# A change to a kernel

A Trainium2 kernel in Tile for eight cores. Each change is traced through the code before it is run; then its result is given, and at the end why.

## The inputs

From the reference program:

~~~python
D_MODEL = 2048
BATCH = 1
SEQ = 256
DEPTH = 1
CHUNK = 64
Q_BLOCK = 128
MIX_WIDTH = D_MODEL
MLA_HEADS = 8
MLA_Q_RANK = 512
MLA_KV_RANK = 256
MLA_NOPE_DIM = 128
MLA_ROPE_DIM = 64
MLA_V_DIM = 128
FOX_HEADS = 8
FOX_HEAD_DIM = 128
D_FF = 5632
MACARON_WEIGHT = 0.5
ROPE_THETA = 10000.0
EPS = 1e-6
N_MOD = 9
FOX_WIDTH = FOX_HEADS * FOX_HEAD_DIM
IN_SIZES = (MLA_Q_RANK, MLA_KV_RANK, MLA_ROPE_DIM, FOX_WIDTH, FOX_WIDTH, FOX_WIDTH, FOX_HEADS)
IN_WIDTH = sum(IN_SIZES)
IN_OFFSETS = tuple(int(v) for v in np.cumsum(IN_SIZES)[:-1])
kernel_name = "hybrid_mla_fox_macaron_adaln_block"
_drawn_inputs = setup_float32
def setup_float32(seed: int = 0) -> dict:
    key = jax.random.key(0)
    ks = jax.random.split(key, 32)
    f32 = jnp.float32
    L, D = DEPTH, D_MODEL
    def w(k, shape, fan_in, mult=1.0):
        return jax.random.normal(k, shape, f32) * (mult * fan_in ** -0.5)
    def gain(k, dim):
        return 1.0 + 0.05 * jax.random.normal(k, (L, dim), f32)
    return {
        "x": jax.random.normal(ks[0], (BATCH, SEQ, D), f32),
        "c": jax.random.normal(ks[1], (BATCH, D), f32),
        "w_ada": w(ks[2], (L, D, N_MOD * D), D, 0.5),
        "b_ada": 0.02 * jax.random.normal(ks[3], (L, N_MOD * D), f32),
        "g_ffn1_pre": gain(ks[4], D),
        "g_ffn1_post": gain(ks[5], D),
        "w1_gate": w(ks[6], (L, D, D_FF), D),
        "w1_up": w(ks[7], (L, D, D_FF), D),
        "w1_down": w(ks[8], (L, D_FF, D), D_FF),
        "g_mix_pre": gain(ks[9], D),
        "g_mix_post": gain(ks[10], D),
        "w_in": w(ks[11], (L, D, IN_WIDTH), D),
        "b_forget": jax.random.uniform(ks[12], (L, FOX_HEADS), f32, 1.0, 4.0),
        "g_q_a": gain(ks[13], MLA_Q_RANK),
        "w_uq": w(ks[14], (L, MLA_Q_RANK, MLA_HEADS * (MLA_NOPE_DIM + MLA_ROPE_DIM)), MLA_Q_RANK),
        "g_kv_a": gain(ks[15], MLA_KV_RANK),
        "w_ukv": w(ks[16], (L, MLA_KV_RANK, MLA_HEADS * (MLA_NOPE_DIM + MLA_V_DIM)), MLA_KV_RANK),
        "w_o": w(ks[17], (L, MIX_WIDTH, D), MIX_WIDTH),
        "g_ffn2_pre": gain(ks[18], D),
        "g_ffn2_post": gain(ks[19], D),
        "w2_gate": w(ks[20], (L, D, D_FF), D),
        "w2_up": w(ks[21], (L, D, D_FF), D),
        "w2_down": w(ks[22], (L, D_FF, D), D_FF),
    }
def setup_float32(seed=0):
    import zlib
    import numpy as np
    out = dict(_drawn_inputs(seed))
    spreads = {}
    factors = {'g_ffn1_pre': 5.306,
     'g_ffn1_post': 6.992,
     'g_mix_pre': 3.447,
     'g_mix_post': 3.882,
     'g_q_a': 8.0,
     'g_kv_a': 6.447,
     'g_ffn2_pre': 5.647,
     'g_ffn2_post': 8.0}
    for name, (base, spread) in spreads.items():
        noise = np.random.default_rng([zlib.crc32(name.encode()), seed]).standard_normal(out[name].shape)
        drawn = base * np.exp(spread * noise) if base else spread * noise
        out[name] = __import__('jax').numpy.asarray(drawn.astype(out[name].dtype))
    for name, factor in factors.items():
        out[name] = (out[name] * factor).astype(out[name].dtype)
    return out
def setup_inputs():
    return {k: jnp.asarray(v).astype(jnp.bfloat16) for k, v in setup_float32(0).items()}
~~~

## The kernel

This version passes the check below. Parts that the changes do not touch are left out, as marked.

~~~python
import math
import numpy as np
import ml_dtypes
import concourse.bass as bass
from concourse import mybir
F32 = mybir.dt.float32
BF = mybir.dt.bfloat16
FH = mybir.dt.float16
AF = mybir.ActivationFunctionType
OP = mybir.AluOpType
AX = mybir.AxisListType
P = 128
D = 2048
KD = 16
NF = 6
EPS = 1e-6
AHEAD = 2.35
NEG = -1e30
def input_shard_spec():
    a = ("core_a", "core_b", "hbm")
    spec = {}
    for n in ("w1_gate", "w1_up", "w2_gate", "w2_up"):
        spec[n] = (None, None, a)
    for n in ("w1_down", "w2_down"):
        spec[n] = (None, a, None)
    return spec
def _consts():
    i = np.arange(P)
    ident = np.eye(P)
# ... lines 30 to 44 left out
def _sel():
    e = np.zeros((104, P))
    for i in range(64):
        e[40 + i, i] = 1.0
        e[40 + (i + 32) % 64, 64 + i] = 1.0
    return e.astype(np.float16)
def kernel(tc, ins, outs):
    nc = tc.nc
    out = outs[0]
    G = [list(range(8))]
# ... lines 55 to 58 left out
    with contextlib.ExitStack() as st:
        sb = st.enter_context(tc.sbuf_pool(name="sb", bufs=1))
# ... lines 61 to 64 left out
        py = st.enter_context(tc.psum_pool(name="py", bufs=2))
        ps = st.enter_context(tc.psum_pool(name="ps", bufs=3))
        def T(shape, dt, name):
            return sb.tile(shape, dt, name=name, tag=name)
        def W(shape, dt, name):
            return wk.tile(shape, dt, name=name, tag=name)
        def V(shape, dt, name):
            return w1p.tile(shape, dt, name=name, tag=name)
        nc.scalar.preload_act_table_set("natural_log_exp_and_others")
        epst = T([P, 1], F32, "epst")
        nc.vector.memset(epst[:], EPS)
        def rsqrt(o, i, scale):
            nc.scalar.activation(o, i, AF.Ln, bias=epst[:], scale=scale)
            nc.scalar.activation(o, o, AF.Exp, scale=-0.5)
        def silu_mul(o, g, u, n):
            e = W([P, P], F32, "sg")
            nc.scalar.activation(e[0:n, :], g, AF.Exp, scale=-1.0)
            nc.scalar.activation(e[0:n, :], e[0:n, :], AF.Ln, bias=1.0)
            nc.scalar.activation(e[0:n, :], e[0:n, :], AF.Exp, scale=-1.0)
            nc.vector.tensor_mul(e[0:n, :], e[0:n, :], g)
            nc.vector.tensor_mul(o, e[0:n, :], u)
# ... lines 86 to 97 left out
        def gather(dst, src, pattern):
            s = next(semi)
            i = cc.remote_dma_broadcast_einops(dst, src, remote_sem=s, repeat=pattern)
            cc.wait_inc(s, i, acquire=[dst])
        heavy = []
        gates = []
        tiny = []
        def load(dst, src):
            i = nc.sync.dma_start(out=dst, in_=src)
            n = 2 * int(np.prod(dst.shape))
            us = 0.06 + n * max(1.0, 512 / (2 * dst.shape[-1])) / 360e3
            acc = 0.0
            for j, t in reversed(heavy):
                if acc >= AHEAD:
                    tc.add_manual_dep(i.ins, j.ins.name,
                                      mybir.DependencyInfo(mybir.DependencyClass.Sync, mybir.DependencyReason.DATA), reason="window")
                    break
                acc += t
            for gi in gates:
                tc.add_manual_dep(i.ins, gi.name, mybir.DependencyInfo(mybir.DependencyClass.Sync, mybir.DependencyReason.DATA), reason="gate")
            gates.clear()
            heavy.append((i, us))
            if tiny and len(heavy) > 16:
                tiny.pop(0)()
            return i
        cb = T([P, 3 * P], BF, "cb")
        nc.scalar.dma_start(out=cb[:], in_=cb_d[:, :])
        ident = cb[:, 0:P]
# ... lines 126 to 129 left out
        causalm = cb[:, 2 * P:3 * P]
        onesb_t = T([P, P], BF, "onesb")
        nc.vector.memset(onesb_t[:], 1.0)
        onesb = onesb_t[:]
        o256 = T([P, P], BF, "o256")
        nc.vector.memset(o256[:], 1.0 / 256)
        o512 = T([P, P], BF, "o512")
# ... lines 137 to 139 left out
        onesf = onesf_t[:]
        par = T([112, P], BF, "par")
# ... lines 142 to 147 left out
        x_tok = [wk.tile([P, D], BF, name="xtok", tag="big4") for a in range(2)]
# ... lines 149 to 152 left out
        for n, name in enumerate(names):
            nc.gpsimd.dma_start(out=par[16 + n * 16:32 + n * 16, :], in_=ins[name][0, :].rearrange("(k p) -> k p", p=P))
        def load_ada(j):
            tt = []
            for h in range(2):
                t = wad.tile([P, 8, 256], BF, name="wada", tag="wada")
                tt.append(t)
                for e in range(2):
                    r0 = h * 1024 + e * 512
                    src = ins["w_ada"][0, r0:r0 + 512, bass.ds(pid * 256 + j * D, 256)]
                    load(t[:, e * 4:(e + 1) * 4, :], src.rearrange("(k p) c -> p k c", p=P))
            return tt
        wa = {0: load_ada(0), 1: load_ada(1)}
        nc.sync.dma_start(out=bown[:].rearrange("j c p -> j (c p)"), in_=bv[:, bass.ds(pid * 256, 256)])
        wA = T([P, KD, 768], BF, "wA")
        wB = T([P, KD, 640], BF, "wB")
        wd = T([P, 6, D], BF, "wd")
        nc.gpsimd.memset(wd[64:128, 2, :], 0.0)
        hT = [T([P, 6, P], FH, f"hT{a}") for a in range(2)]
        for a in range(2):
            nc.gpsimd.memset(hT[a][64:128, 2, :], 0.0)
        def load_gu(pre, nm, c0, n, t, off, kp):
            src = ins[f"{pre}_{nm}"][0, :, c0:c0 + n].rearrange("(k p) c -> p k c", p=P)
            for k in range(0, KD, kp):
                load(t[:, k:k + kp, off:off + n], src[:, k:k + kp, :])
        def load_d(pre, g):
            c = slice(g * 512, (g + 1) * 512)
            src = ins[f"{pre}_down"]
            load(wd[:, 0:2, c], src[0, 0:256, c].rearrange("(f p) c -> p f c", p=P))
            load(wd[0:64, 2, c], src[0, 256:320, c])
            load(wd[:, 3:5, c], src[0, 320:576, c].rearrange("(f p) c -> p f c", p=P))
            load(wd[:, 5, c], src[0, 576:704, c])
        def load_ffn(pre, ada=()):
            for pt in (("gate", 0, 320, wA, 0, 4), ("up", 0, 256, wB, 0, 4), ("up", 256, 448, wA, 320, 2), ("gate", 320, 384, wB, 256, 2)):
                load_gu(pre, *pt)
            for g in range(4):
                load_d(pre, g)
            for j in ada:
                wa[j] = load_ada(j)
        xo = T([32, D], BF, "xo")
        for a in range(2):
            nc.sync.dma_start(out=xo[a * 16:(a + 1) * 16, :], in_=ins["x"][0, bass.ds(pid * 16 + a * P, 16), :])
        wfo = T([P, 2, 8], BF, "wfo")
        bf_ = T([1, 2], BF, "bf_")
        gq, gkv = ins["g_q_a"], ins["g_kv_a"]
        cf = T([P, 2 * P], F32, "cf")
        sel = T([104, P], FH, "sel")
        sel_d = nc.inline_tensor(_sel(), name="seld")
        wfv = ins["w_in"][0, bass.ds(pid * 256, 256), 3904:3912].rearrange("(k p) c -> p k c", p=P)
        for d_, s_ in ((wfo[:], wfv), (bf_[0:1, 0:1], ins["b_forget"][0:1, bass.ds(pid, 1)]),
                       (glr[0:4, :], gq[0, 0:416].rearrange("(s p) -> s p", p=104)), (glr[4:5, 0:96], gq[0:1, 416:512]),
                       (glr[4:5, 96:104], gkv[0:1, 0:8]), (glr[5:7, :], gkv[0, 8:216].rearrange("(s p) -> s p", p=104)),
                       (glr[7:8, 0:40], gkv[0:1, 216:256]), (cf[:], cf_d[:, :]), (sel[:], sel_d[:, :])):
            tiny.append(lambda d_=d_, s_=s_: nc.sync.dma_start(out=d_, in_=s_))
        pT_ps = ps.tile([P, 112], BF, name="pT_ps", tag="ps")
        nc.tensor.transpose(pT_ps[:, 0:16], par[0:16, :], ident[0:16, 0:16])
        cond = T([P, 16], FH, "cond")
        ce = T([P, 16], F32, "ce")
        nc.scalar.activation(ce[:], pT_ps[:, 0:16], AF.Exp, scale=-1.0)
        nc.vector.tensor_scalar(out=ce[:], in0=ce[:], scalar1=1.0, scalar2=None, op0=OP.add)
        nc.vector.reciprocal(out=ce[:], in_=ce[:])
        nc.vector.tensor_mul(cond[:], ce[:], pT_ps[:, 0:16])
        pT2 = ps.tile([P, 112], BF, name="pT2", tag="ps")
        nc.tensor.transpose(pT2[:, :], par[:, :], ident[0:112, 0:112])
        gains = T([P, 6, 16], F32, "gains")
        nc.vector.tensor_copy(out=gains[:].rearrange("p a b -> p (a b)"), in_=pT2[:, 16:112])
        badaT = T([P, 9, 2], F32, "badaT")
        def load_bias():
            bT = ps.tile([P, 2, 10], BF, name="bT", tag="ps")
            for c in range(2):
                nc.tensor.transpose(bT[:, c, 0:9], bown[:, c, :], ident[0:9, 0:9])
            nc.vector.tensor_copy(out=badaT[:].rearrange("p j c -> p c j"), in_=bT[:, :, 0:9])
        rope2 = cf[:, :]
        modown = {}
        def modvec(j):
            i = [i for i, v in enumerate(vsets) if j in v][0]
            if i not in modown:
                modown[i] = W([P, 2 * len(vsets[i])], F32, f"modown{i}")
            n = vsets[i].index(j)
            pm = ps.tile([P, 2], F32, name="pm", tag="ps")
            for c in range(2):
                for k in range(KD):
                    nc.tensor.matmul(pm[:, c:c + 1], lhsT=wa[j][k // 8][:, k % 8, c * P:(c + 1) * P],
                                     rhs=cond[:, k:k + 1], start=(k == 0), stop=(k == KD - 1))
            if j == 0:
                load_bias()
            nc.vector.tensor_add(modown[i][:, 2 * n:2 * n + 2], pm[:], badaT[:, j, :])
        def modsend(i):
            gather(modall[i][:], modown[i][:], "R p f -> S p R f")
        def mods(i):
            for j in vsets[i]:
                modvec(j)
            modsend(i)
        def mvec(j):
            for i, vs in enumerate(vsets):
                if j in vs:
                    n = vs.index(j)
                    return modall[i][:, :, 2 * n:2 * n + 2]
        def gain(i):
            return gains[:, i, :].rearrange("p (r c) -> p r c", c=2)
        def make_B(j_sc, gi, name):
            t = T([P, 8, 2], F32, name)
            nc.vector.scalar_tensor_tensor(out=t[:], in0=mvec(j_sc), scalar=1.0, in1=gain(gi), op0=OP.add, op1=OP.mult)
            return t[:].rearrange("p r c -> p (r c)")
        def make_A(j, gi, wgt, name):
            t = T([P, 8, 2], F32, name)
            nc.vector.scalar_tensor_tensor(out=t[:], in0=mvec(j), scalar=float(wgt), in1=gain(gi), op0=OP.mult, op1=OP.mult)
            return t[:].rearrange("p r c -> p (r c)")
        def make_S(j, name):
            t = T([P, 8, 2], F32, name)
            nc.vector.tensor_copy(out=t[:], in_=mvec(j))
            return t[:].rearrange("p r c -> p (r c)")
# ... lines 265 to 267 left out
        for a in range(2):
            ss = W([P, 1], F32, "ss")
            junk = xnT[a][:].rearrange("p k t -> p (k t)").bitcast(BF)
            nc.scalar.activation(junk, x_tok[a][:], AF.Square, accum_out=ss[:])
            rs = W([P, 1], F32, "rs")
            rsqrt(rs[:], ss[:], 1.0 / D)
            dg = W([P, P], FH, "dg")
            nc.vector.tensor_scalar(out=dg[:], in0=ident, scalar1=rs[:], scalar2=None, op0=OP.mult)
            dgs.append(dg)
        def xprep(a, g):
            tp = py.tile([P, 4, P], F32, name="tp", tag="yp")
            for kk in range(4):
                k = g * 4 + kk
                nc.tensor.matmul(tp[:, kk, :], lhsT=x_tok[a][:, k * P:(k + 1) * P], rhs=dgs[a][:], start=True, stop=True)
            if g % 2 == 0:
                nc.scalar.copy(out=xnT[a][:, g * 4:(g + 1) * 4, :], in_=tp[:])
            else:
                nc.vector.tensor_copy(out=xnT[a][:, g * 4:(g + 1) * 4, :], in_=tp[:])
        xT = [T([P, KD, 16], F32, f"xT{a}") for a in range(2)]
        xx = [T([P, 16], F32, f"xx{a}") for a in range(2)]
        def own_x():
            tpo = ps.tile([P, KD, 32], BF, name="tpo", tag="ps")
            for k in range(KD):
                nc.tensor.transpose(tpo[:, k, :], xo[:, k * P:(k + 1) * P], ident[0:32, 0:32])
            for a in range(2):
                nc.vector.tensor_copy(out=xT[a][:], in_=tpo[:, :, a * 16:(a + 1) * 16])
        def colsums(sq, n):
            pst = ps.tile([P, n, 16], F32, name="pst", tag="ps")
            for k in range(KD):
                nc.tensor.matmul(pst[:], lhsT=onesb, rhs=sq[:, :, k, :], start=(k == 0), stop=(k == KD - 1))
            return pst
        def own_xx():
            for a in range(2):
                sq = w1p.tile([P, 1, KD, 16], BF, name="xsq", tag="s3")
                nc.scalar.activation(sq[:, 0, :, :], xT[a][:], AF.Square)
                pst = colsums(sq[:], 1)
                nc.vector.tensor_copy(out=xx[a][:], in_=pst[:, 0, :])
        def warm(n):
            t = py.tile([P, 4, P], F32, name="warm", tag="yp")
            for _ in range(n):
                nc.tensor.matmul(t[:].rearrange("p a b -> p (a b)"), lhsT=ident, rhs=x_tok[0][:, 0:512], start=True, stop=True)
        for g in range(4):
            xprep(0, g)
# ... lines 311 to 328 left out
        def gate_up(f, hk, a):
            t = pg.tile([P, 2, P], F32, name="gu", tag="gu")
            gu_mm(f, hk, t, 0)
            gu_mm(f, hk, t, 1)
            gu_act(f, a, t)
        def gate_up_split(f, hk, a):
            t = pg.tile([P, 2, P], F32, name="gu", tag="gu")
            gu_mm(f, hk, t, 0)
            def rest():
                gu_mm(f, hk, t, 1)
                gu_act(f, a, t)
            return rest
        def gate_up2(hkf):
            tt = [pg.tile([P, 4, P], F32, name="gu2", tag="gu") for _ in range(2)]
            for a in range(2):
                for f in range(2):
                    gu_mm(f, hkf(a), tt[f][:, 2 * a:2 * a + 2, :], 0)
            for f in range(2):
                for a in range(2):
                    gu_mm(f, hkf(a), tt[f][:, 2 * a:2 * a + 2, :], 1)
                for a in range(2):
                    gu_act(f, a, tt[f][:, 2 * a:2 * a + 2, :])
        def gu_mm(f, hk, t, w):
            def mm(u, lf):
                for k in range(KD):
                    nc.tensor.matmul(t[:, u, :], lhsT=lf(k), rhs=hk(k), start=(k == 0), stop=(k == KD - 1))
            if f < 2:
                if w == 0:
                    mm(0, lambda k: wA[:, k, f * P:(f + 1) * P])
                else:
                    mm(1, lambda k: wB[:, k, f * P:(f + 1) * P])
            elif f == 2:
                if w == 0:
                    mm(0, lambda k: wA[:, k, 256:384])
            elif w == 0:
                mm(1, lambda k: wA[:, k, f * P:(f + 1) * P])
            else:
                mm(0, lambda k: wB[:, k, (f - 1) * P:f * P])
        def gu_act(f, a, t):
            if f == 2:
                silu_mul(hT[a][0:64, f, :], t[0:64, 0, :], t[64:128, 0, :], 64)
            else:
                silu_mul(hT[a][:, f, :], t[:, 0, :], t[:, 1, :], P)
        def proj_out(i, a, terms, fill=None, evac=None, step=2):
            ysend = wk.tile([P, 8, KD, 16], FH, name="ysend", tag="big4")
            for g in range(4):
                t = py.tile([P, 4, P], F32, name="yp", tag="yp")
                for jj in range(4):
                    dk = g * 4 + jj
                    for n, (lf, rhs) in enumerate(terms):
                        nc.tensor.matmul(t[:, jj, :], lhsT=lf(dk), rhs=rhs, start=(n == 0), stop=(n == len(terms) - 1))
                src = t[:].rearrange("p k (s t) -> p k s t", s=8)
                dst = ysend[:, :, g * 4:(g + 1) * 4, :].rearrange("p s k t -> p k s t")
                (evac or (nc.scalar.copy if g % 2 == 0 else nc.vector.tensor_copy))(out=dst, in_=src)
                if g % step == step - 1:
                    k0, k1 = (g + 1 - step) * 4, (g + 1) * 4
                    s = next(semi)
                    o = yrecv[i][a][:, :, k0 * 16:k1 * 16]
                    inc = cc.remote_dma_broadcast_einops(o, ysend[:, :, k0:k1, :].rearrange("p s k t -> p s (k t)"),
                                                         remote_sem=s, rearrange="R p S f -> S p R f")
                    cc.wait_inc(s, inc, acquire=[o])
                if fill:
                    fill(g)
            return yrecv[i][a]
        def go(g, n=1):
            for _ in range(n):
                next(g, None)
        def reduce_dve(yr):
            y = w1p.tile([P, KD, 16], F32, name="ysum", tag="xb")
            nc.vector.tensor_reduce(out=y[:].rearrange("p k t -> p (k t)"), in_=yr[:].rearrange("p r f -> p f r"),
                                    axis=AX.X, op=OP.add)
            return y
        def reduce(yr):
            yp = ps.tile([P, KD, 16], F32, name="ysum", tag="ps")
            for h in range(2):
                for r in range(8):
                    nc.tensor.matmul(yp[:, h * 8:(h + 1) * 8, :].rearrange("p k t -> p (k t)"), lhsT=identh,
                                     rhs=yr[:, r, h * 128:(h + 1) * 128], start=(r == 0), stop=(r == 7))
            return yp
        def bk(v):
            return v.unsqueeze(2).to_broadcast([P, KD, 16])
        def bt(v):
            return v.unsqueeze(1).to_broadcast([P, KD, 16])
        def exchange(yr, a, A, B, S, i):
            x, x2 = xT[a], xx[a]
            B = B() if callable(B) else B
            xb = V([P, KD, 16], F32, "xb")
            AB = W([P, KD], F32, "AB")
            nc.vector.tensor_mul(AB[:], A, B)
            nc.vector.tensor_mul(xb[:], x[:], bk(B))
            yield
            y = reduce(yr() if callable(yr) else yr)
            s3 = V([P, 3, KD, 16], BF, "s3")
            t = V([P, KD, 16], F32, "yA")
            tb = V([P, KD, 16], F32, "tb")
            yield
            nc.vector.tensor_mul(t[:], y[:], bk(A))
            nc.scalar.activation(s3[:, 0, :, :], y[:], AF.Square)
            nc.scalar.activation(s3[:, 2, :, :], t[:], AF.Square)
            nc.vector.tensor_mul(s3[:, 1, :, :], x[:], t[:])
            nc.vector.tensor_mul(tb[:], y[:], bk(AB[:]))
            yield
            pst = colsums(s3, 3)
            r = W([P, 16], F32, "r")
            rsqrt(r[:], pst[:, 0, :], 1.0 / D)
            u = W([P, 16], F32, "u")
            nc.vector.tensor_mul(u[:], pst[:, 2, :], r[:])
            nc.vector.scalar_tensor_tensor(out=u[:], in0=pst[:, 1, :], scalar=2.0, in1=u[:], op0=OP.mult, op1=OP.add)
            nc.vector.tensor_mul(u[:], u[:], r[:])
            nc.vector.tensor_add(x2[:], u[:], x2[:])
            r2 = W([P, 16], F32, "r2")
            rsqrt(r2[:], x2[:], 1.0 / D)
            yield
            nc.vector.tensor_mul(tb[:], tb[:], bt(r[:]))
            nc.vector.tensor_add(xb[:], xb[:], tb[:])
            nc.vector.tensor_mul(xb[:], xb[:], bt(r2[:]))
            ho = W([P, KD, 16], FH, "ho")
            nc.vector.tensor_add(ho[:], xb[:], bk(S() if callable(S) else S))
            gather(hall[i][a][:], ho[:].rearrange("p k t -> p (k t)"), "R p f -> S p R f")
            yield
            nc.vector.tensor_mul(t[:], t[:], bt(r[:]))
            nc.vector.tensor_add(x[:], x[:], t[:])
            yield
        def hk_of(i, a):
            v = hall[i][a][:].rearrange("p r (k t) -> p r k t", t=16)
            return lambda k: v[:, :, k, :]
        def down(i, a, fill=None, evac=None, step=2):
            return proj_out(i, a, [((lambda dk, f=f: wd[:, f, dk * P:(dk + 1) * P]), hT[a][:, f, :]) for f in range(6)], fill, evac, step)
        wi = T([P, KD, 512], BF, "wi")
        w_in = ins["w_in"]
        QS = [(s, slice(0, 96 if s == 4 else 104)) for s in range(5)]
        KVS = [(4, slice(96, 104)), (5, slice(0, 104)), (6, slice(0, 104)), (7, slice(0, 40))]
        nc.gpsimd.memset(wi[:, :, 105:128], 0.0)
        gl = T([104, 8], F32, "gl")
        def ld_in(c0, off, n, kp):
            src = w_in[0, :, off].rearrange("(k p) c -> p k c", p=P)
            for k in range(0, KD, kp):
                load(wi[:, k:k + kp, c0:c0 + n], src[:, k:k + kp, :])
        def load_lat():
            ld_in(1, bass.ds(pid * 104, 104), 104, 8)
        def load_fox(n):
            ld_in(128 + n * 128, bass.ds(pid * 128 + 832 + n * 1024, 128), 128, 4)
        wraw_t = []
        def load_up():
            wraw = wad.tile([P, 2048], BF, name="wraw", tag="wada")
            wq = wraw[:, 0:960].rearrange("p (s c) -> p s c", c=192)
            wk_ = wraw[:, 960:1984].rearrange("p (s c) -> p s c", c=256)
            v = ins["w_uq"][0, :, bass.ds(pid * 192, 192)]
            nc.sync.dma_start(out=wq[0:104, 0:4, :], in_=v[0:416].rearrange("(s p) c -> p s c", p=104))
            nc.sync.dma_start(out=wq[0:96, 4, :], in_=v[416:512])
            v = ins["w_ukv"][0, :, bass.ds(pid * 256, 256)]
            nc.sync.dma_start(out=wk_[96:104, 0, :], in_=v[0:8])
            nc.sync.dma_start(out=wk_[0:104, 1:3, :], in_=v[8:216].rearrange("(s p) c -> p s c", p=104))
            nc.sync.dma_start(out=wk_[0:40, 3, :], in_=v[216:256])
            wraw_t.extend([wq, wk_])
        wo = T([P, 2, D], BF, "wo")
        def load_wo():
            for n in range(2):
                for c in range(0, D, 1024):
                    load(wo[:, n, c:c + 1024], ins["w_o"][0, bass.ds(pid * 128 + n * 1024, 128), c:c + 1024])
        wuqt = []
        wkv = T([104, 4, 256], FH, "wkv")
        bsel = T([1, 1], F32, "bsel")
        def prep():
            wq, wk_ = wraw_t
            wuq = sb.tile([104, 5, 256], FH, name="wuq", tag="xnT0")
            wuqt.append(wuq)
            for s, rs in QS:
                nc.vector.tensor_scalar(out=wuq[rs, s, 0:192], in0=wq[rs, s, :], scalar1=gl[rs, s:s + 1], scalar2=None, op0=OP.mult)
            for rs, ss in ((slice(0, 104), slice(0, 4)), (slice(0, 96), slice(4, 5))):
                nc.vector.tensor_copy(out=wuq[rs, ss, 192:224], in_=wuq[rs, ss, 160:192])
                nc.vector.tensor_copy(out=wuq[rs, ss, 224:256], in_=wuq[rs, ss, 128:160])
            for s, rs in KVS:
                nc.vector.tensor_scalar(out=wkv[rs, s - 4, :], in0=wk_[rs, s - 4, :], scalar1=gl[rs, s:s + 1], scalar2=None, op0=OP.mult)
        def prep_g():
            gather(wf[:], wfo[:].rearrange("p k c -> p (k c)"), "R p f -> S p R f")
            tg = ps.tile([104, 8], BF, name="tg", tag="ps")
            nc.tensor.transpose(tg[:], glr[:], ident[0:8, 0:8])
            nc.vector.tensor_copy(out=gl[:], in_=tg[:])
        def prep_f():
            v = wf[:].rearrange("p r (k c) -> p (r k) c", c=8)
            nc.vector.tensor_copy(out=wi[:, :, 0:1], in_=v[:, :, bass.ds(pidv, 1)])
            nc.vector.tensor_copy(out=bsel[:], in_=bf_[0:1, 0:1])
        def h1k(a):
            return lambda k: h1[a][:, k, :]
        load_ffn("w1", (2, 4))
        load_up()
        wa[3] = load_ada(3)
        load_lat()
        for n in (2, 0, 1):
            load_fox(n)
        wa[5] = load_ada(5)
        load_wo()
        wa[7] = load_ada(7)
        wa[6] = load_ada(6)
        H = [h1k(0), h1k(1)]
        for a in range(2):
            for f in range(2):
                gate_up(f, H[a], a)
        for f in range(2, 6):
            gate_up(f, H[0], 0)
        prep_g()
        gate_up(2, H[1], 1)
        yrA = down(0, 0)
        modvec(2)
        modvec(4)
        modsend(1)
        gate_up(3, H[1], 1)
        A1, B2 = make_A(2, 1, 0.5, "A1"), make_B(4, 2, "B2")
        exA = exchange(yrA, 0, A1, B2, lambda: S2, 0)
        go(exA, 3)
        gate_up(4, H[1], 1)
        go(exA)
        modvec(3)
        modsend(2)
        S2 = make_S(3, "S2")
        go(exA)
        gate_up(5, H[1], 1)
        prep_f()
        prep()
        go(exA)
        kfT, vf, kn, kr, vm, lgf, nrow = [], [], [], [], [], [], []
        SCM = 1.0 / math.sqrt(192.0)
        SCF = 1.0 / math.sqrt(128.0)
        def softmax_p(S, n, scale):
            w = n * P
            mx = W([P, 1], F32, "mx")
            nc.vector.reduce_max(out=mx[:], in_=S[:, 0:w], axis=AX.X)
            nm = W([P, 1], F32, "nm")
            nc.vector.tensor_scalar(out=nm[:], in0=mx[:], scalar1=-scale, scalar2=None, op0=OP.mult)
            pr = V([P, 256], F32, "pr")
            sm = W([P, 1], F32, "sm")
            nc.scalar.activation(pr[:, 0:w], S[:, 0:w], AF.Exp, bias=nm[:], scale=scale, accum_out=sm[:])
            rc = W([P, 1], F32, "rc")
            nc.vector.reciprocal(out=rc[:], in_=sm[:])
            pb = W([P, 256], FH, "pb")
            nc.vector.tensor_scalar(out=pb[:, 0:w], in0=pr[:, 0:w], scalar1=rc[:], scalar2=None, op0=OP.mult)
            return pb
        def attend(pb, n, vs):
            pt = ps.tile([P, 2, P], FH, name="pt", tag="ps")
            for b in range(n):
                nc.tensor.transpose(pt[:, b, :], pb[:, b * P:(b + 1) * P], identh)
            pT = V([P, 2, P], FH, "pT")
            nc.vector.tensor_copy(out=pT[:, 0:n, :], in_=pt[:, 0:n, :])
            po = ps.tile([P, P], F32, name="po", tag="ps")
            for b in range(n):
                nc.tensor.matmul(po[:], lhsT=vs[b], rhs=pT[:, b, :], start=(b == 0), stop=(b == n - 1))
            oT = W([P, P], FH, "oT")
            nc.scalar.copy(out=oT[:], in_=po[:])
            return oT
        def mixer_half(a):
            hk = hk_of(0, a)
            def projT(c0, n):
                t = pg.tile([P, 2, P], F32, name="gu", tag="gu")
                for k in range(KD):
                    nc.tensor.matmul(t[0:n, 0, :], lhsT=wi[:, k, c0:c0 + n], rhs=hk(k), start=(k == 0), stop=(k == KD - 1))
                return t
            t = projT(0, 128)
            lat = V([105, P], FH, "lat")
            nc.vector.tensor_copy(out=lat[:], in_=t[0:105, 0, :])
            f96 = slice(0, 1)
            z = V([P, P], F32, "z")
            nc.vector.tensor_scalar(out=z[f96, :], in0=t[f96, 0, :], scalar1=bsel[f96, :], scalar2=None, op0=OP.add)
            gather(latall[a][:], lat[1:105, :], "R p f -> S p R f")
            yield
            t = projT(384, 128)
            vT = V([P, P], FH, "vT")
            nc.vector.tensor_copy(out=vT[:], in_=t[:, 0, :])
            tv = ps.tile([P, P], FH, name="tv", tag="ps")
            nc.tensor.transpose(tv[:], vT[:], identh)
            v = T([P, P], FH, f"vf{a}")
            nc.vector.tensor_copy(out=v[:], in_=tv[:])
            vf.append(v)
            yield
            L = latall[a]
            wuq = wuqt[0]
            sq = V([104, 8, P], BF, "lsq")
            nc.scalar.activation(sq[:, 4:8, :], L[:, 4:8, :], AF.Square)
            nc.vector.tensor_mul(sq[:, 0:4, :], L[:, 0:4, :], L[:, 0:4, :])
            tk = pg.tile([P, 3, P], F32, name="pkv", tag="gu")
            tq = pg.tile([P, 2, P], F32, name="pq", tag="gu")
            pst = ps.tile([P, 2 * P + 1], F32, name="plat", tag="ps")
            nc.tensor.matmul(tk[:, 2, :], lhsT=sel[:], rhs=L[:, 7, :], start=True, stop=True)
            for s, rs in KVS:
                nc.tensor.matmul(tk[:, 0, :], lhsT=wkv[rs, s - 4, 0:P], rhs=L[rs, s, :], start=(s == 4), stop=(s == 7))
            for s, rs in KVS:
                nc.tensor.matmul(tk[:, 1, :], lhsT=L[rs, s, :], rhs=wkv[rs, s - 4, P:2 * P], start=(s == 4), stop=(s == 7))
            for u in range(2):
                for s, rs in QS:
                    nc.tensor.matmul(tq[:, u, :], lhsT=wuq[rs, s, u * P:(u + 1) * P], rhs=L[rs, s, :], start=(s == 0), stop=(s == 4))
            for s, rs in KVS:
                nc.tensor.matmul(pst[:, 0:P], lhsT=o256[rs, :], rhs=sq[rs, s, :], start=(s == 4), stop=(s == 7))
            for s, rs in KVS:
                nc.tensor.matmul(pst[:, 2 * P:2 * P + 1], lhsT=sq[rs, s, :], rhs=o256[rs, 0:1], start=(s == 4), stop=(s == 7))
            for s, rs in QS:
                nc.tensor.matmul(pst[:, P:2 * P], lhsT=o512[rs, :], rhs=sq[rs, s, :], start=(s == 0), stop=(s == 4))
            k1 = w1p.tile([P, P], F32, name="k1", tag="az")
            nc.vector.tensor_mul(k1[:], tk[:, 2, :], rope2[:, a * P:(a + 1) * P])
            kr_ = T([64, P], FH, f"kr{a}")
            nc.vector.tensor_add(kr_[:], k1[0:64, :], k1[64:128, :])
            kr.append(kr_)
            yield
            az = V([P, P], F32, "az")
            nc.scalar.activation(az[f96, :], z[f96, :], AF.Abs)
            nc.scalar.activation(az[f96, :], az[f96, :], AF.Exp, scale=-1.0)
            nc.scalar.activation(az[f96, :], az[f96, :], AF.Ln, bias=1.0)
            nc.vector.scalar_tensor_tensor(out=z[f96, :], in0=z[f96, :], scalar=0.0, in1=az[f96, :], op0=OP.min, op1=OP.subtract)
            nc.vector.tensor_scalar(out=z[f96, :], in0=z[f96, :], scalar1=-math.sqrt(128.0), scalar2=None, op0=OP.mult)
            ncum = T([P, P], F32, f"ncum{a}")
            nc.vector.tensor_tensor_scan(out=ncum[f96, :], data0=onesf[f96, :], data1=z[f96, :],
                                         initial=0.0 if a == 0 else nrow[0][f96, P - 1:P], op0=OP.mult, op1=OP.add)
            nrow.append(ncum)
            t = projT(128, 128)
            qf = V([P, P], FH, "qf")
            nc.scalar.copy(out=qf[:], in_=t[:, 0, :])
            yield
            t = projT(256, 128)
            kf = T([P, P], FH, f"kf{a}")
            nc.scalar.copy(out=kf[:], in_=t[:, 0, :])
            kfT.append(kf)
            Sf = ps.tile([P, 256], F32, name="S", tag="ps")
            for b in range(a + 1):
                o = Sf[:, b * P:(b + 1) * P]
                nc.tensor.matmul(o, lhsT=qf[:], rhs=kfT[b][:], start=True, stop=False)
                if b == a:
                    nc.tensor.matmul(o, lhsT=ident, rhs=causalm, start=False, stop=False)
                nc.tensor.matmul(o, lhsT=onesf[f96, :], rhs=nrow[b][f96, :], start=False, stop=True)
            yield
            r = V([P, 2 * P + 1], F32, "lr")
            rsqrt(r[:], pst[:], 1.0)
            rr = V([P, P], F32, "rr")
            nc.vector.tensor_mul(rr[:], rope2[:, a * P:(a + 1) * P], r[:, P:2 * P])
            k_ = T([P, P], FH, f"kn{a}")
            nc.vector.tensor_mul(k_[:], tk[:, 0, :], r[:, 0:P])
            kn.append(k_)
            v_ = T([P, P], FH, f"vm{a}")
            nc.scalar.activation(v_[:], tk[:, 1, :], AF.Copy, scale=r[:, 2 * P:2 * P + 1])
            vm.append(v_)
            qm = V([P, P], FH, "qm")
            nc.vector.tensor_mul(qm[:], tq[:, 0, :], r[:, P:2 * P])
            rt = V([P, P], F32, "rt")
            nc.vector.tensor_mul(rt[:], tq[:, 1, :], rr[:])
            qr = V([64, P], FH, "qr")
            nc.vector.tensor_add(qr[:], rt[0:64, :], rt[64:128, :])
            yield
            S = ps.tile([P, 256], F32, name="S", tag="ps")
            for b in range(a + 1):
                o = S[:, b * P:(b + 1) * P]
                nc.tensor.matmul(o, lhsT=qm[:], rhs=kn[b][:], start=True, stop=False)
                if b == a:
                    nc.tensor.matmul(o, lhsT=ident, rhs=chunkm, start=False, stop=False)
                nc.tensor.matmul(o, lhsT=qr[:], rhs=kr[b][:], start=False, stop=True)
            yield
            pbF = softmax_p(Sf, a + 1, SCF)
            yield
            pbM = softmax_p(S, a + 1, SCM)
            yield
            oF = attend(pbF, a + 1, [t[:] for t in vf])
            yield
            oM = attend(pbM, a + 1, [t[:] for t in vm])
            yield
            yr2[a] = proj_out(1, a, [((lambda dk: wo[:, 0, dk * P:(dk + 1) * P]), oM[:]),
                                     ((lambda dk: wo[:, 1, dk * P:(dk + 1) * P]), oF[:])], fillo.get(a))
            yield
        yr2 = [None, None]
        fillo = {}
        mA, mB = mixer_half(0), mixer_half(1)
        def fillB(g):
            if g == 1:
                go(mA)
        yrB = down(0, 1, fillB, evac=nc.scalar.copy)
        load_ffn("w2")
        wa[8] = load_ada(8)
        exB = exchange(yrB, 1, A1, B2, S2, 0)
        go(mA, 9)
        go(exB, 2)
        modvec(5)
        modsend(3)
        go(mA, 1)
        go(exB)
        fillo[0] = lambda g: go(exB) if g in (1, 3) else None
        go(mA, 1)
        modvec(7)
        modvec(6)
        modsend(4)
        go(exB)
        A2 = make_A(5, 3, 1.0, "A2")
        B3, S3 = make_B(7, 4, "B3"), make_S(6, "S3")
        ex2A = exchange(yr2[0], 0, A2, B3, S3, 1)
        go(ex2A, 4)
        go(mB)
        go(ex2A)
        go(mB, 4)
        go(ex2A)
        h20, h21 = hk_of(1, 0), hk_of(1, 1)
        gate_up(0, h20, 0)
        go(mB, 4)
        gate_up(1, h20, 0)
        go(mB, 2)
        gate_up(2, h20, 0)
        go(mB, 1)
        gate_up(3, h20, 0)
        ex2B = exchange(yr2[1], 1, A2, B3, S3, 1)
        go(ex2B)
        gate_up(4, h20, 0)
        go(ex2B, 2)
        gate_up(5, h20, 0)
        go(ex2B, 2)
        go(ex2B)
        ccst.close()
        yrecv.append([sb.tile([P, 8, 256], FH, name=f"yr2{a}", tag=f"yrecv0{a}") for a in range(2)])
        fin = sb.tile([P, 2, D], BF, name="fin", tag="wi")
        cc = ccst.enter_context(tc.collective(replica_groups=G, shared_outs=[fin[:], modall[5][:]] + [t[:] for t in yrecv[2]], sems=11))
        semi = iter(cc.sems)
        def final(yr, a, parts):
            kp = KD // parts
            sq = V([P, 3, KD, 16], BF, "s3")
            yA = V([P, KD, 16], F32, "yA")
            ys = ps.tile([P, KD, 16], F32, name="ysum", tag="ps")
            pst = ps.tile([P, 16], F32, name="pst", tag="ps")
            for h in range(parts):
                c = slice(h * kp, (h + 1) * kp)
                for r in range(8):
                    nc.tensor.matmul(ys[:, c, :].rearrange("p k t -> p (k t)"), lhsT=identh,
                                     rhs=yr[:, r, h * kp * 16:(h + 1) * kp * 16], start=(r == 0), stop=(r == 7))
                nc.scalar.activation(sq[:, 0, c, :], ys[:, c, :], AF.Square)
                nc.vector.tensor_mul(yA[:, c, :], ys[:, c, :], A3[:, c].unsqueeze(2).to_broadcast([P, kp, 16]))
            for k in range(KD):
# ... lines 757 to 761 left out
            ob = sb.tile([16, KD, P], BF, name="ob", tag="xo")
            for g in range(2):
# ... lines 764 to 766 left out
                tp = ps.tile([16, 8, P], BF, name="tpf", tag="ps")
# ... lines 768 to 790 left out
~~~

## The check

Each version is built for the chip and then run in the instruction-level simulator with its race detector on. The run must end, and the outputs must be finite and agree with the reference within bounds. A version can fail by a data race, a semaphore race, a deadlock, NaN or inf, wrong values, a read of memory that it has not written, or a refusal by the build. The simulator fills memory that was never written with NaN and refuses most reads of bytes that still belong to an earlier tile. Tile gives a tile its slot at its first write; tiles of one tag take their slots in the order in which the code first writes them, while other ready work may be reordered; a deadlock over slots is found when the kernel is built.

## Change 1, to the kernel above

~~~diff
--- before.py
+++ after.py
@@ -175,6 +175,7 @@
             src = ins[f"{pre}_{nm}"][0, :, c0:c0 + n].rearrange("(k p) c -> p k c", p=P)
             for k in range(0, KD, kp):
                 load(t[:, k:k + kp, off:off + n], src[:, k:k + kp, :])
+                yield
         def load_d(pre, g):
             c = slice(g * 512, (g + 1) * 512)
             src = ins[f"{pre}_down"]
@@ -183,12 +184,17 @@
             load(wd[:, 3:5, c], src[0, 320:576, c].rearrange("(f p) c -> p f c", p=P))
             load(wd[:, 5, c], src[0, 576:704, c])
         def load_ffn(pre, ada=()):
+            for _ in ffn_loads(pre, ada):
+                pass
+        def ffn_loads(pre, ada=()):
             for pt in (("gate", 0, 320, wA, 0, 4), ("up", 0, 256, wB, 0, 4), ("up", 256, 448, wA, 320, 2), ("gate", 320, 384, wB, 256, 2)):
-                load_gu(pre, *pt)
+                yield from load_gu(pre, *pt)
             for g in range(4):
                 load_d(pre, g)
+                yield
             for j in ada:
                 wa[j] = load_ada(j)
+                yield
         xo = T([32, D], BF, "xo")
         for a in range(2):
             nc.sync.dma_start(out=xo[a * 16:(a + 1) * 16, :], in_=ins["x"][0, bass.ds(pid * 16 + a * P, 16), :])
@@ -291,10 +297,11 @@
                 nc.tensor.transpose(tpo[:, k, :], xo[:, k * P:(k + 1) * P], ident[0:32, 0:32])
             for a in range(2):
                 nc.vector.tensor_copy(out=xT[a][:], in_=tpo[:, :, a * 16:(a + 1) * 16])
+        mmo = [None]
         def colsums(sq, n):
             pst = ps.tile([P, n, 16], F32, name="pst", tag="ps")
             for k in range(KD):
-                nc.tensor.matmul(pst[:], lhsT=onesb, rhs=sq[:, :, k, :], start=(k == 0), stop=(k == KD - 1))
+                mmo[0] = nc.tensor.matmul(pst[:], lhsT=onesb, rhs=sq[:, :, k, :], start=(k == 0), stop=(k == KD - 1))
             return pst
         def own_xx():
             for a in range(2):
@@ -376,7 +383,7 @@
                 for jj in range(4):
                     dk = g * 4 + jj
                     for n, (lf, rhs) in enumerate(terms):
-                        nc.tensor.matmul(t[:, jj, :], lhsT=lf(dk), rhs=rhs, start=(n == 0), stop=(n == len(terms) - 1))
+                        mmo[0] = nc.tensor.matmul(t[:, jj, :], lhsT=lf(dk), rhs=rhs, start=(n == 0), stop=(n == len(terms) - 1))
                 src = t[:].rearrange("p k (s t) -> p k s t", s=8)
                 dst = ysend[:, :, g * 4:(g + 1) * 4, :].rearrange("p s k t -> p k s t")
                 (evac or (nc.scalar.copy if g % 2 == 0 else nc.vector.tensor_copy))(out=dst, in_=src)
@@ -457,7 +464,7 @@
         wi = T([P, KD, 512], BF, "wi")
         w_in = ins["w_in"]
         QS = [(s, slice(0, 96 if s == 4 else 104)) for s in range(5)]
-        KVS = [(4, slice(96, 104)), (5, slice(0, 104)), (6, slice(0, 104)), (7, slice(0, 40))]
+        KVS = [(4, slice(0, 104)), (5, slice(0, 104)), (6, slice(0, 104)), (7, slice(0, 40))]
         nc.gpsimd.memset(wi[:, :, 105:128], 0.0)
         gl = T([104, 8], F32, "gl")
         def ld_in(c0, off, n, kp):
@@ -488,6 +495,7 @@
                     load(wo[:, n, c:c + 1024], ins["w_o"][0, bass.ds(pid * 128 + n * 1024, 128), c:c + 1024])
         wuqt = []
         wkv = T([104, 4, 256], FH, "wkv")
+        nc.gpsimd.memset(wkv[0:96, 0, :], 0.0)
         bsel = T([1, 1], F32, "bsel")
         def prep():
             wq, wk_ = wraw_t
@@ -498,8 +506,11 @@
             for rs, ss in ((slice(0, 104), slice(0, 4)), (slice(0, 96), slice(4, 5))):
                 nc.vector.tensor_copy(out=wuq[rs, ss, 192:224], in_=wuq[rs, ss, 160:192])
                 nc.vector.tensor_copy(out=wuq[rs, ss, 224:256], in_=wuq[rs, ss, 128:160])
-            for s, rs in KVS:
+            for s, rs in [(4, slice(96, 104))] + KVS[1:]:
                 nc.vector.tensor_scalar(out=wkv[rs, s - 4, :], in0=wk_[rs, s - 4, :], scalar1=gl[rs, s:s + 1], scalar2=None, op0=OP.mult)
+        o256m = sb.tile([104, P], BF, name="o256m", tag="par")
+        nc.gpsimd.memset(o256m[:], 0.0)
+        nc.gpsimd.memset(o256m[96:104, :], 1.0 / 256)
         def prep_g():
             gather(wf[:], wfo[:].rearrange("p k c -> p (k c)"), "R p f -> S p R f")
             tg = ps.tile([104, 8], BF, name="tg", tag="ps")
@@ -517,10 +528,6 @@
         load_lat()
         for n in (2, 0, 1):
             load_fox(n)
-        wa[5] = load_ada(5)
-        load_wo()
-        wa[7] = load_ada(7)
-        wa[6] = load_ada(6)
         H = [h1k(0), h1k(1)]
         for a in range(2):
             for f in range(2):
@@ -581,9 +588,12 @@
             def projT(c0, n):
                 t = pg.tile([P, 2, P], F32, name="gu", tag="gu")
                 for k in range(KD):
-                    nc.tensor.matmul(t[0:n, 0, :], lhsT=wi[:, k, c0:c0 + n], rhs=hk(k), start=(k == 0), stop=(k == KD - 1))
+                    mm = nc.tensor.matmul(t[0:n, 0, :], lhsT=wi[:, k, c0:c0 + n], rhs=hk(k), start=(k == 0), stop=(k == KD - 1))
+                    if k == 0:
+                        lastmm[0] = mm.ins
                 return t
             t = projT(0, 128)
+            pe.insert(0, lastmm[0])
             lat = V([105, P], FH, "lat")
             nc.vector.tensor_copy(out=lat[:], in_=t[0:105, 0, :])
             f96 = slice(0, 1)
@@ -610,49 +620,23 @@
             pst = ps.tile([P, 2 * P + 1], F32, name="plat", tag="ps")
             nc.tensor.matmul(tk[:, 2, :], lhsT=sel[:], rhs=L[:, 7, :], start=True, stop=True)
             for s, rs in KVS:
+                nc.tensor.matmul(pst[:, 0:P], lhsT=(o256m if s == 4 else o256)[rs, :], rhs=sq[rs, s, :], start=(s == 4), stop=(s == 7))
+            for s, rs in KVS:
+                nc.tensor.matmul(pst[:, 2 * P:2 * P + 1], lhsT=sq[rs, s, :], rhs=(o256m if s == 4 else o256)[rs, 0:1], start=(s == 4), stop=(s == 7))
+            for s, rs in QS:
+                nc.tensor.matmul(pst[:, P:2 * P], lhsT=o512[rs, :], rhs=sq[rs, s, :], start=(s == 0), stop=(s == 4))
+            for s, rs in KVS:
                 nc.tensor.matmul(tk[:, 0, :], lhsT=wkv[rs, s - 4, 0:P], rhs=L[rs, s, :], start=(s == 4), stop=(s == 7))
-            for s, rs in KVS:
-                nc.tensor.matmul(tk[:, 1, :], lhsT=L[rs, s, :], rhs=wkv[rs, s - 4, P:2 * P], start=(s == 4), stop=(s == 7))
             for u in range(2):
                 for s, rs in QS:
                     nc.tensor.matmul(tq[:, u, :], lhsT=wuq[rs, s, u * P:(u + 1) * P], rhs=L[rs, s, :], start=(s == 0), stop=(s == 4))
             for s, rs in KVS:
-                nc.tensor.matmul(pst[:, 0:P], lhsT=o256[rs, :], rhs=sq[rs, s, :], start=(s == 4), stop=(s == 7))
-            for s, rs in KVS:
-                nc.tensor.matmul(pst[:, 2 * P:2 * P + 1], lhsT=sq[rs, s, :], rhs=o256[rs, 0:1], start=(s == 4), stop=(s == 7))
-            for s, rs in QS:
-                nc.tensor.matmul(pst[:, P:2 * P], lhsT=o512[rs, :], rhs=sq[rs, s, :], start=(s == 0), stop=(s == 4))
+                nc.tensor.matmul(tk[:, 1, :], lhsT=L[rs, s, :], rhs=wkv[rs, s - 4, P:2 * P], start=(s == 4), stop=(s == 7))
             k1 = w1p.tile([P, P], F32, name="k1", tag="az")
             nc.vector.tensor_mul(k1[:], tk[:, 2, :], rope2[:, a * P:(a + 1) * P])
             kr_ = T([64, P], FH, f"kr{a}")
             nc.vector.tensor_add(kr_[:], k1[0:64, :], k1[64:128, :])
             kr.append(kr_)
-            yield
-            az = V([P, P], F32, "az")
-            nc.scalar.activation(az[f96, :], z[f96, :], AF.Abs)
-            nc.scalar.activation(az[f96, :], az[f96, :], AF.Exp, scale=-1.0)
-            nc.scalar.activation(az[f96, :], az[f96, :], AF.Ln, bias=1.0)
-            nc.vector.scalar_tensor_tensor(out=z[f96, :], in0=z[f96, :], scalar=0.0, in1=az[f96, :], op0=OP.min, op1=OP.subtract)
-            nc.vector.tensor_scalar(out=z[f96, :], in0=z[f96, :], scalar1=-math.sqrt(128.0), scalar2=None, op0=OP.mult)
-            ncum = T([P, P], F32, f"ncum{a}")
-            nc.vector.tensor_tensor_scan(out=ncum[f96, :], data0=onesf[f96, :], data1=z[f96, :],
-                                         initial=0.0 if a == 0 else nrow[0][f96, P - 1:P], op0=OP.mult, op1=OP.add)
-            nrow.append(ncum)
-            t = projT(128, 128)
-            qf = V([P, P], FH, "qf")
-            nc.scalar.copy(out=qf[:], in_=t[:, 0, :])
-            yield
-            t = projT(256, 128)
-            kf = T([P, P], FH, f"kf{a}")
-            nc.scalar.copy(out=kf[:], in_=t[:, 0, :])
-            kfT.append(kf)
-            Sf = ps.tile([P, 256], F32, name="S", tag="ps")
-            for b in range(a + 1):
-                o = Sf[:, b * P:(b + 1) * P]
-                nc.tensor.matmul(o, lhsT=qf[:], rhs=kfT[b][:], start=True, stop=False)
-                if b == a:
-                    nc.tensor.matmul(o, lhsT=ident, rhs=causalm, start=False, stop=False)
-                nc.tensor.matmul(o, lhsT=onesf[f96, :], rhs=nrow[b][f96, :], start=False, stop=True)
             yield
             r = V([P, 2 * P + 1], F32, "lr")
             rsqrt(r[:], pst[:], 1.0)
@@ -671,6 +655,20 @@
             qr = V([64, P], FH, "qr")
             nc.vector.tensor_add(qr[:], rt[0:64, :], rt[64:128, :])
             yield
+            az = V([P, P], F32, "az")
+            nc.scalar.activation(az[f96, :], z[f96, :], AF.Abs)
+            nc.scalar.activation(az[f96, :], az[f96, :], AF.Exp, scale=-1.0)
+            nc.scalar.activation(az[f96, :], az[f96, :], AF.Ln, bias=1.0)
+            nc.vector.scalar_tensor_tensor(out=z[f96, :], in0=z[f96, :], scalar=0.0, in1=az[f96, :], op0=OP.min, op1=OP.subtract)
+            nc.vector.tensor_scalar(out=z[f96, :], in0=z[f96, :], scalar1=-math.sqrt(128.0), scalar2=None, op0=OP.mult)
+            ncum = T([P, P], F32, f"ncum{a}")
+            nc.vector.tensor_tensor_scan(out=ncum[f96, :], data0=onesf[f96, :], data1=z[f96, :],
+                                         initial=0.0 if a == 0 else nrow[0][f96, P - 1:P], op0=OP.mult, op1=OP.add)
+            nrow.append(ncum)
+            t = projT(128, 128)
+            qf = V([P, P], FH, "qf")
+            nc.scalar.copy(out=qf[:], in_=t[:, 0, :])
+            yield
             S = ps.tile([P, 256], F32, name="S", tag="ps")
             for b in range(a + 1):
                 o = S[:, b * P:(b + 1) * P]
@@ -679,52 +677,74 @@
                     nc.tensor.matmul(o, lhsT=ident, rhs=chunkm, start=False, stop=False)
                 nc.tensor.matmul(o, lhsT=qr[:], rhs=kr[b][:], start=False, stop=True)
             yield
+            t = projT(256, 128)
+            kf = T([P, P], FH, f"kf{a}")
+            nc.scalar.copy(out=kf[:], in_=t[:, 0, :])
+            kfT.append(kf)
+            Sf = ps.tile([P, 256], F32, name="S", tag="ps")
+            for b in range(a + 1):
+                o = Sf[:, b * P:(b + 1) * P]
+                nc.tensor.matmul(o, lhsT=qf[:], rhs=kfT[b][:], start=True, stop=False)
+                if b == a:
+                    nc.tensor.matmul(o, lhsT=ident, rhs=causalm, start=False, stop=False)
+                nc.tensor.matmul(o, lhsT=onesf[f96, :], rhs=nrow[b][f96, :], start=False, stop=True)
+            yield
+            pbM = softmax_p(S, a + 1, SCM)
+            yield
             pbF = softmax_p(Sf, a + 1, SCF)
             yield
-            pbM = softmax_p(S, a + 1, SCM)
+            oM = attend(pbM, a + 1, [t[:] for t in vm])
             yield
             oF = attend(pbF, a + 1, [t[:] for t in vf])
-            yield
-            oM = attend(pbM, a + 1, [t[:] for t in vm])
             yield
             yr2[a] = proj_out(1, a, [((lambda dk: wo[:, 0, dk * P:(dk + 1) * P]), oM[:]),
                                      ((lambda dk: wo[:, 1, dk * P:(dk + 1) * P]), oF[:])], fillo.get(a))
             yield
         yr2 = [None, None]
+        lastmm, pe = [None], []
         fillo = {}
         mA, mB = mixer_half(0), mixer_half(1)
         def fillB(g):
             if g == 1:
                 go(mA)
+                gates.append(pe[0])
+                wa[5] = load_ada(5)
+                load_wo()
+                wa[7] = load_ada(7)
+                wa[6] = load_ada(6)
         yrB = down(0, 1, fillB, evac=nc.scalar.copy)
-        load_ffn("w2")
-        wa[8] = load_ada(8)
+        w2l = ffn_loads("w2", (8,))
         exB = exchange(yrB, 1, A1, B2, S2, 0)
-        go(mA, 9)
+        go(mA, 8)
         go(exB, 2)
         modvec(5)
         modsend(3)
         go(mA, 1)
         go(exB)
-        fillo[0] = lambda g: go(exB) if g in (1, 3) else None
         go(mA, 1)
+        fillo[0] = lambda g: go(exB) if g == 1 else None
+        go(mA, 1)
+        gates.append(mmo[0].ins)
+        go(w2l, 6)
         modvec(7)
         modvec(6)
         modsend(4)
-        go(exB)
+        go(exB, 2)
         A2 = make_A(5, 3, 1.0, "A2")
         B3, S3 = make_B(7, 4, "B3"), make_S(6, "S3")
         ex2A = exchange(yr2[0], 0, A2, B3, S3, 1)
         go(ex2A, 4)
+        gates.append(mmo[0].ins)
+        go(w2l, 1000)
         go(mB)
         go(ex2A)
         go(mB, 4)
         go(ex2A)
         h20, h21 = hk_of(1, 0), hk_of(1, 1)
         gate_up(0, h20, 0)
+        go(mB, 2)
+        gate_up(1, h20, 0)
         go(mB, 4)
-        gate_up(1, h20, 0)
-        go(mB, 2)
         gate_up(2, h20, 0)
         go(mB, 1)
         gate_up(3, h20, 0)
~~~

### Trace

1. Hunks in order.
   - `load_gu` becomes a generator. `load_ffn` drains the new `ffn_loads`, which yields per load group (buffers wA, wB, wd; tag wada).
   - `mmo[0]` records the last matmul of `colsums` and `proj_out`.
   - KVS entry 4 becomes rows 0:104. `wkv[0:96, 0, :]` is zeroed, and `prep` keeps rows 96:104 for slot 4.
   - `o256m` [104,128] BF goes on tag "par".
   - wa[5], wo, wa[7] and wa[6] loads move into `fillB`, gated on a projection matmul.
   - `projT` records its k=0 matmul; `pe` stores it.
   - `mixer_half`: the pst groups come earlier, the rsqrt block comes before the forget gate, and MLA scores, softmax and attend come before FoX.
   - Main sequence: w2 loads are split by `go(w2l, 6)` and `go(w2l, 1000)`; the exB, mA and mB step counts change.

2. Generators. Does `load_ffn("w1", (2, 4))` still issue anything? Yes: `for _ in ffn_loads(pre, ada): pass` runs it, and `yield from load_gu(pre, *pt)` runs the inner one. For w2 the yields are 4 (gate, kp 4), 4 (up, kp 4), 8, 8, 4 (`load_d`), 1 (ada): 29. `go(w2l, 6)` issues four gate loads into wA and two into wB; `go(w2l, 1000)` finishes, including wa[8]. Both precede `gate_up(0, h20, 0)`, so no w2 weight is read before its load is written in program order. The old w1 readers of wA and wB (gate_up 0 to 5 on both halves) and of wd (`down(0, 0)` and `down(0, 1)`) all come earlier, so Tile sees every WAR pair. No printed `modvec(8)` lies between the old and new places of wa[8].

3. Zero-padded contraction. Slot 4 now contracts 104 rows. Who writes the extra operands? `nc.gpsimd.memset(wkv[0:96, 0, :], 0.0)` writes rows 0 to 95 over all 256 columns; `[(4, slice(96, 104))] + KVS[1:]` writes rows 96 to 103. L rows 0 to 103 of every slot come from `gather(latall[a][:], lat[1:105, :], ...)`, and `sq[:, 4:8, :]` covers all 104 rows. Rows 0 to 95 of slot 4 hold q latents, finite, and are multiplied by zero. Slot 7 still uses rows 0:40. The k and v sums are therefore the old ones.

4. The sum of squares uses `(o256m if s == 4 else o256)[rs, :]`. o256m is zero, then `o256m[96:104, :]` is 1/256. These overlapping memsets are a WAW pair that Tile tracks, in that order. The rhs form `[rs, 0:1]` has the same values. dtypes are BF against BF for sq, and FH against FH for wkv and L. Operands start at partition 0, a legal row tile.

5. Tag "par": does o256m overwrite live bytes? par is [112,128] BF, 256 B per partition, and o256m needs the same, so no space is added. Printed readers of par are the transposes into pT_ps and pT2, both earlier in the code. The memset waits for those; they need only early gpsimd and other input DMAs, none behind the memset. Lines 311 to 328 and the tail are partly left out; no printed line reads par later.

6. PSUM groups. In pst the groups run one after another: columns 0:128 (s=4..7), column 256, columns 128:256. The Trainium skill's PSUM page says a `first_mm` clears written bits over the bank, not data, so finished groups keep their sums and no open group is interrupted. tk: column block 2, then 0, then 1, with tq in another tile between; each group closes before the next one in its bank opens. pst is 1028 B, inside one bank.

7. Mixer order. Yields now: 1 lat, 2 vf, 3 latent products and kr, 4 rsqrt/kn/vm/qm/qr, 5 qf, 6 S, 7 kf/Sf, 8 pbM, 9 pbF, 10 oM, 11 oF, 12 proj_out. S at 6 reads qm, kn, qr (from 4) and kr (from 3). Sf at 7 reads qf, nrow (5) and kf (7). z lives from 1 to 5 and the other half starts only after mA has ended. k1 and az share a tag, and k1 is read before az is written. tk and tq are now consumed at 4, before the next `projT`, so "gu" pressure falls.

8. Step counts. mA: 1 in fillB, then 8, 1, 1, 1: twelve. `fillo[0]` is set before the twelfth step, where `fillo.get(a)` is evaluated. exB has six yields: 2, 1, one in fillo at g==1, then 2: six, so hall[0][1] is gathered before `go(mB)` reads it. mB: 1, 4, 2, 4, 1: twelve, and `yr2[1]` exists before ex2B.

9. Does "ps" with three slots jam? At the tightest spot, S and Sf are both consumed by yield 9; then ysum (exB), pm, and pt/po of oM follow, with ysum read at exB's third step. That is ysum plus at most two of pt and po, from a free pool of three. Before the oF attend, ysum is read out. s3, yA, tb and xb of exB stay live across oF, and yA, tb and xb across proj_out; neither uses those tags, and ex2A starts after exB's last step.

10. Gates. `gates.append(pe[0])` names the k=0 matmul of mA's first projection, inserted by `go(mA)` one line earlier, so pe is not empty. lastmm and pe are assigned before the generators run. Could the sync queue close a cycle? Behind this gate lie wa[5], wo, wa[7], wa[6]. The gate matmul needs hall[0][0] and wi, whose loads stand earlier on sync. wa[5] is read by `modvec(5)` and wo by proj_out, both later on PE. If wa[7] or wa[6] waits for a wada slot, it is released by modvec of earlier vectors, at latest modvec(5), which needs nothing behind it.

11. Second gate: after proj_out, mmo is its last matmul (g=2,3 overwrite the fill's colsums). It needs wo, already ahead of it on sync. modvec(7) and modvec(6) need wa loads ahead of the gate. Third gate: ex2A's four steps end with colsums, so mmo is that matmul; it needs yr2[0], sent by proj_out on every core, and A2 and B3 from modsend(3) and (4). None needs the remaining w2 loads. Every edge points backwards in code order, so no cycle appears.

12. Remote tickets: `next(semi)` is called equally often; exB's gather moves behind the two proj_out sends and modsend(4), identically on all cores. Destinations hall[0][1], yrecv[1][0] and modall are separate names. The moved gather takes its own `next(semi)` and thus shares no semaphore.

13. Weighing: nothing printed fails. The riskiest new access is slot 4's full-height read, closed by `nc.gpsimd.memset(wkv[0:96, 0, :], 0.0)` and the two o256m memsets; next is the par slot reuse. The remaining doubt is in unseen lines. The forecast is a pass.

Verdict before the run: it passes the check (chance of passing: 86 in 100).

### Result

The version passed the check.

## Why change 1 passed

A near version deadlocked:

~~~text
concourse.bass_interp.DeadlockException: Deadlock detected!
Tile pm_1606 (needed by I-1607, InstMatmult from kernel.py::241) is waiting for a slot of tag 'ps' of pool 'ps' (bufs=3); all of that tag's slots are held by S_1554, S_1577, ysum_1585.
If the tiles on a line above must be live at the same time, raise bufs= for their tag or give some of them another tag.
Core 0, ins I-1608, InstMatmult from kernel.py::241 deadlocked waiting for instruction I-1607, InstMatmult from kernel.py::241 to start in instruction I-1608
Core 0, ins I-1609, InstMatmult from kernel.py::241 deadlocked waiting for instruction I-1608, InstMatmult from kernel.py::241 to start in instruction I-1609
[cut]
~~~

From that version to this one:

~~~diff
--- before.py
+++ after.py
@@ -716,9 +716,9 @@
         w2l = ffn_loads("w2", (8,))
         exB = exchange(yrB, 1, A1, B2, S2, 0)
-        go(mA, 6)
+        go(mA, 8)
         go(exB, 2)
         modvec(5)
         modsend(3)
-        go(mA, 3)
+        go(mA, 1)
         go(exB)
         go(mA, 1)
~~~

The tightest place is the three-slot tag `ps` at `modvec(5)`. `fillB` runs one step of `mA` and `go(mA, 8)` eight more, nine in all, so `pbM = softmax_p(S, ...)` and `pbF = softmax_p(Sf, ...)` are both written before `go(exB, 2)` writes `ysum`. The two score tiles can be released, and when `modvec(5)` writes `pm`, only `ysum` still awaits later code.

The near version has `go(mA, 6)`. Seven steps write `S` at the sixth and `Sf` (also named `S`) at the seventh, but read neither. `go(exB, 2)` adds `ysum`, read only at the third step of `exB`. The message names exactly these holders, `S_1554, S_1577, ysum_1585`, and the waiter `pm_1606`. Their readers come after `modvec(5)`: the softmaxes in `go(mA, 3)`, the `ysum` reads in the following `go(exB)`. Why those readers could not overtake is likely Vector order behind the `tensor_add` that reads `pm`; the message does not say.

The rule comes from the code and the message: a slot frees only when its tile's readers have run, so a tag must not be full of tiles whose readers cannot run until the next tile has been written. The original kernel was protected by `go(mA, 9)`: ten steps before `exB`.

On a chip. No chip run of this version is shown, and a pass in the simulator leaves that open.

The trace in hindsight. Step 9 decided it: "S and Sf are both consumed by yield 9", with the step counts of step 8 (1, 8, 1, 1, 1: twelve), which recount correctly.

Step 12 is false in "moves behind the two proj_out sends". In the kernel before the change the gather of `exB` is its fifth step, reached by `fillo[0]` at `g == 3`, and `fill(g)` follows the second send. It already stood behind both; only `modsend(4)` is newly ahead.

Step 13 ranks slot 4's full-height read as the riskiest place, whereas the near run points to `ps`.

Step 5 rests partly on left-out lines for `par`, step 10 on the unprinted `bufs` of `wada`. Step 10 also leaves out `wraw`, a tile of that tag which `prep` releases, not a `modvec`; `prep` is written earlier too. The pass settles both doubts for the check.

To carry over. When generator steps are re-timed around a small PSUM tag, list at each new tile of that tag which earlier tiles still have their readers later in the code; a full list of slots there can deadlock.
